# A change to a kernel

A Trainium2 kernel in Tile. Each change is traced through the code before it is run; then its result is given, and at the end why.

## The inputs

From the reference program:

~~~python
D_MODEL = 1024
BATCH = 1
SEQ = 256
DEPTH = 2
D_MIX = D_MODEL
GLA_HEADS = 4
GLA_DK = 64
GLA_DV = 128
GLA_QK = GLA_HEADS * GLA_DK
GLA_WIDTH = GLA_HEADS * GLA_DV
GLA_LOWRANK = 16
GLA_TAU = 16.0
GLA_CHUNK = 64
SSD_HEADS = 8
SSD_HEADDIM = 64
SSD_WIDTH = SSD_HEADS * SSD_HEADDIM
SSD_GROUPS = 2
SSD_STATE = 64
SSD_BC = SSD_GROUPS * SSD_STATE
SSD_CONV = 4
SSD_CONV_DIM = SSD_WIDTH + 2 * SSD_BC
SSD_CHUNK = 128
D_FF = 3584
N_EXPERTS = 8
TOP_K = 2
EPS = 1e-6
IN_SIZES = (GLA_QK, GLA_QK, GLA_WIDTH, GLA_WIDTH, GLA_LOWRANK,
            SSD_WIDTH, SSD_WIDTH, SSD_BC, SSD_BC, SSD_HEADS)
IN_SPLITS = [int(s) for s in np.cumsum(IN_SIZES)[:-1]]
D_IN_PROJ = int(sum(IN_SIZES))
kernel_name = "hybrid_gla_ssd_adaln_moe_trunk"
~~~

The reference program's inputs, by name, type and shape:

~~~text
x: float32 [1, 256, 1024]
c: float32 [1, 1024]
ada_w: float32 [2, 1024, 6144]
ada_b: float32 [2, 6144]
norm1_w: float32 [2, 1024]
w_in: float32 [2, 1024, 2840]
gla_a_w: float32 [2, 16, 256]
gla_a_b: float32 [2, 256]
gla_norm_w: float32 [2, 128]
conv_w: float32 [2, 4, 768]
conv_b: float32 [2, 768]
dt_bias: float32 [2, 8]
a_log: float32 [2, 8]
d_skip: float32 [2, 8]
ssd_norm_w: float32 [2, 512]
w_out: float32 [2, 1024, 1024]
norm2_w: float32 [2, 1024]
ffn_w_gate: float32 [1, 1024, 3584]
ffn_w_up: float32 [1, 1024, 3584]
ffn_w_down: float32 [1, 3584, 1024]
router_w: float32 [1, 1024, 8]
moe_w_gate: float32 [1, 8, 1024, 3584]
moe_w_up: float32 [1, 8, 1024, 3584]
moe_w_down: float32 [1, 8, 3584, 1024]
final_norm_w: float32 [1024]
~~~

## The kernel

This version passes the check below. Parts that the changes do not touch are left out, as marked.

~~~python
from collections import deque
from contextlib import ExitStack
import concourse.bass as bass
import concourse.tile as tile
from concourse import mybir
from concourse._compat import with_exitstack
F = mybir.dt.float32
R = mybir.dt.float32r
BF = mybir.dt.bfloat16
I32 = mybir.dt.int32
U32 = mybir.dt.uint32
AF = mybir.ActivationFunctionType
OP = mybir.AluOpType
AX = mybir.AxisListType
P = 128
# ... lines 16 to 18 left out
FF = 3584
FC = 512
NFC = FF // FC
NE = 8
# ... lines 23 to 29 left out
HALF = P // 2
# ... lines 31 to 43 left out
def trunk(ctx: ExitStack, tc: tile.TileContext, a: dict, out: bass.AP):
    nc = tc.nc
    pe, dve, act, pool, sp = nc.tensor, nc.vector, nc.scalar, nc.gpsimd, nc.sync
    const = ctx.enter_context(tc.tile_pool(name="const", bufs=1))
    wpool = ctx.enter_context(tc.tile_pool(name="wpool", bufs=NH))
    main = ctx.enter_context(tc.tile_pool(name="main", bufs=1))
# ... lines 50 to 52 left out
    def nm(s):
        uid[0] += 1
        return f"{s}_{uid[0]}"
    def ps_mm():
        return psum.tile([P, 512], F, name=nm("mm"), tag="mm", bufs=3)
    def ps_t():
        return psum.tile([P, 512], F, name=nm("pt"), tag="t", bufs=1)
# ... lines 60 to 71 left out
    debts, slots, inuse = deque(), deque(f"s{i}" for i in range(NH)), deque()
# ... lines 73 to 85 left out
        held = {taken[i] for i in raws}
# ... lines 87 to 97 left out
    def free_order(tags):
# ... lines 99 to 101 left out
        return sorted(tags, key=lambda g: last[g])
    def pump():
        n = len(raws)
        while n < len(extra) and state["dma"] < len(plan):
            i = state["dma"]
            kind, what, shape = plan[i]
            state["dma"] += 1
            if kind == "bar":
                continue
            if kind == "ada":
                l, j, k = what
                view = a["ada_w"][l, k * 256:(k + 1) * 256, j * D:(j + 1) * D].rearrange("(k p) n -> p k n", p=P)
            elif kind == "adah":
# ... lines 115 to 123 left out
            if i > 9 and late:
                late.popleft()()
# ... lines 126 to 131 left out
    def split_half(r, shape, i):
        n = shape[0] // 2
        src = r[:, i * n:(i + 1) * n]
# ... lines 135 to 143 left out
        act.activation(h, src, AF.Copy)
        dve.tensor_tensor(lo, src, h.bitcast(F), op=OP.subtract)
        return i * n, n, h, lo
    def split_whole(r, shape):
        n = shape[0] // 2
        (g0, h), (g1, lo) = slot(shape), slot(shape)
        act.activation(h, r, AF.Copy)
# ... lines 151 to 172 left out
    def fill(limit=99):
        while limit and (slots or state["spare"]) and state["next"] < len(plan):
            i = state["next"]
            kind, what, shape = plan[i]
            if kind == "bar":
# ... lines 178 to 181 left out
            if kind == "w":
# ... lines 183 to 201 left out
            elif kind == "ada" and state["debt"]:
                debts.append([what, i, 0])
                state["next"] += 1
                continue
            elif kind == "ada":
                ada_sum(*what, r)
            else:
                ada_half_sum(*what, r)
            state["next"] += 1
            used(i)
            pump()
    def lows(n=99):
        while put_off and n:
            n -= 1
            put_off.popleft()()
            put_off.popleft()()
    def pass_bar(limit=99):
        assert plan[state["next"]][0] == "bar"
        state["next"] += 1
        pump()
        fill(limit)
    def w_next():
        if state["lazy"] and not state["hold"]:
            fill()
        return ready.popleft()
    def w_done(more=True):
        slots.extend(inuse.popleft())
        if later:
            finalize()
        tick()
        if more and not state["lazy"] and not state["hold"]:
            fill()
    first = main.tile([P, 512], F, name="first", tag="rt", bufs=2)
    prow, brow, c_rows, jp = first[:102, 0:P], first[:96, P:256], first[:DK, 256:384], first[:, 384:512].bitcast(I32)
    sp.dma_start(c_rows, a["c"].rearrange("b (k p) -> (b k) p", p=P))
    x = main.tile([P, 2, D], F, name="x")
    pool.iota(jp, pattern=[[1, P]], base=0, channel_multiplier=-1)
    ident = const.tile([P, P], F, name="ident")
    dve.tensor_scalar(ident, jp, 0.0, None, op0=OP.is_equal)
    mhalf = const.tile([P, 8], F, name="mhalf")
    pool.memset(mhalf, -0.5)
    euler = const.tile([P, 2], F, name="euler")
    pool.memset(euler, 2.718281828459045)
    ones = const.tile([P, 1], F, name="ones")
    pool.memset(ones, 1.0)
    dtb = const.tile([P, 3, NL, 8], F, name="dtb")
    gaw = const.tile([P, NL, 256], F, name="gaw", tag="gaw")[:25]
    pool.memset(gaw, 0.0)
    rw = const.tile([P, DK, NE], F, name="rw")
    sw = const.tile([P, NL, DK, 24], F, name="sw", tag="sw")
    def load_x():
        for t in range(2):
            sp.dma_start(x[:, t, :], a["x"][0, t * P:(t + 1) * P, :])
    def small_loads():
        act.dma_start(brow, a["ada_b"].rearrange("l (s p) -> (l s) p", p=P))
        r0 = 0
        for name, n in (("norm1_w", 16), ("norm2_w", 16), ("gla_norm_w", 2), ("ssd_norm_w", 8), ("conv_b", 12)):
            act.dma_start(prow[r0:r0 + n, :], a[name].rearrange("l (k p) -> (l k) p", p=P))
            r0 += n
        act.dma_start(prow[r0:r0 + 48, :], a["conv_w"].rearrange("l w (k p) -> (l w k) p", p=P))
    small_loads()
    late = deque()
    def load_late(dst, src):
        late.append(lambda: sp.dma_start(dst, src))
    def load_sw(l):
        load_late(sw[:, l, :, 0:16], a["w_in"][l, :, 1536:1552].rearrange("(k p) n -> p k n", p=P))
        load_late(sw[:, l, :, 16:24], a["w_in"][l, :, 2832:2840].rearrange("(k p) n -> p k n", p=P))
    load_sw(0)
    for i, name in enumerate(("dt_bias", "a_log", "d_skip")):
        load_late(dtb[:, i], dram(a[name], 0, [[0, P], [8, NL], [1, 8]]))
    load_late(gaw[0:16], a["gla_a_w"].rearrange("l r d -> r l d"))
    load_late(gaw[24:25], a["gla_a_b"].rearrange("l (o d) -> o l d", o=1))
    load_sw(1)
    load_late(rw, a["router_w"][0].rearrange("(k p) e -> p k e", p=P))
    s_col = const.tile([P, DK], F, name="s_col")
    negA = const.tile([P, NL, 8], F, name="negA")
    pcol = const.tile([P, 102], F, name="pcol")
    bcol = const.tile([P, 2, 6, DK], F, name="bcol")
    mods = const.tile([P, NL, 6, DK], F, name="mods")
    msum = const.tile([P, NL, 6, DK], F, name="msum")
# ... lines 282 to 290 stand in the diff
    def pc(base, l, per, k):
        i = base + l * per + k
        return pcol[:, i:i + 1]
    def make_cols():
        p = ps_mm()
        pe.transpose(p[:, :102], prow, ident[:102, :102])
        pe.transpose(p[:, 128:224], brow, ident[:96, :96])
        act.activation(pcol, p[:, :102], AF.Copy)
        act.activation(bcol.rearrange("p l j k -> p (l j k)"), p[:, 128:224], AF.Copy)
    wide = {}
    accs = big("ada", [2, 2, 512])
    n_acc = [0]
    def ada_acc():
        n_acc[0] ^= 1
        return accs[:, n_acc[0]]
    def mult_add(acc, w, k):
        if k == 0:
            dve.tensor_scalar(acc, w, s_col[:, k:k + 1], None, op0=OP.mult)
        else:
            dve.scalar_tensor_tensor(acc, w, s_col[:, k:k + 1], acc, op0=OP.mult, op1=OP.add)
    def finalize():
        what = later.popleft()
        if what:
            ada_cols(*what)
            if what[2]:
                sums.popleft()
    def finalize_one():
        while later and not later[0]:
            later.popleft()
        if later:
            finalize()
    def ada_cols(l, j, hf):
        ks = slice(4 * hf, 4 * hf + 4)
        p = ps_t()
        for k in range(4):
            pe.transpose(p[:, k * P:(k + 1) * P], wide[l, j][:, hf, k * P:(k + 1) * P], ident)
        junk = main.tile([P, 512], F, name=nm("rt"), tag="rt", bufs=2)
        for k in range(4):
            act.activation(junk[:, k * P:(k + 1) * P], p[:, k * P:(k + 1) * P], AF.Copy,
                           accum_out=msum[:, l, j, 4 * hf + k:4 * hf + k + 1])
        dve.tensor_tensor(mods[:, l, j, ks], msum[:, l, j, ks], bcol[:, l, j, ks], op=OP.add)
    def ada_half_sum(l, j, hf, i, r):
        if (l, j) not in wide:
            wide[l, j] = ada_acc()
        for kk in range(4):
            mult_add(wide[l, j][:, hf], r[:, kk], 4 * i + kk)
    def ada_half_colsum(l, j, hf, p):
        for k in range(4):
            pe.matmul(p[:, k:k + 1], wide[l, j][:, hf, k * P:(k + 1) * P], ones, start=True, stop=True)
    def ada_half_cols(l, hf, p, mid=lambda: None):
        ks = slice(4 * hf, 4 * hf + 4)
        ada_half_colsum(l, 0, hf, p[:, 0:4])
        mid()
        dve.tensor_tensor(mods[:, l, 0:2, ks], p[:, 0:8].rearrange("p (j k) -> p j k", j=2), bcol[:, l, 0:2, ks],
                          op=OP.add)
    def ada_sum(l, j, i, r, kks=(0, 1)):
        if i == 0 and kks[0] == 0:
            ada_need(l, j - 2)
            wide[l, j] = ada_acc()
        acc = wide[l, j].rearrange("p h n -> p (h n)")
        for kk in kks:
            mult_add(acc, r[:, kk], 2 * i + kk)
        if i == 3 and kks[-1] == 1:
            sums.append(6 * l + j)
            later.extend([None] * 4 + [(l, j, 0), (l, j, 1)])
    def ada_need(l, j):
        while debts and 6 * debts[0][0][0] + debts[0][0][1] <= 6 * l + j:
            pay(1)
        while sums and sums[0] <= 6 * l + j:
            finalize()
    def mm3(ps, xh, xl, wh, wl, start, stop):
        pe.matmul(ps, xh, wh, start=start, stop=False)
        pe.matmul(ps, xl, wh, start=False, stop=False)
        pe.matmul(ps, xh, wl, start=False, stop=stop)
    def new_row():
        return main.tile([P, D], F, name=nm("row"), tag="row", bufs=1)
    def row_half(row, col, hf, p):
        for k in range(4):
            kk = hf * 4 + k
            pe.matmul(p[:, k * P:(k + 1) * P], col[:, kk:kk + 1].to_broadcast([P, P]), ident, start=True, stop=True)
        act.activation(row[:, hf * 512:(hf + 1) * 512], p, AF.Copy)
    def row_bcast(col):
        row = new_row()
        for hf in range(2):
            row_half(row, col, hf, ps_mm())
# ... lines 376 to 401 left out
    def scaled(eng, tmp, src, scale, shift):
        for k in range(len(scale)):
            if eng is act and shift is None:
                act.activation(tmp[:, k], src[:, k], AF.Copy, scale=scale[k])
            elif eng is act:
                act.activation(tmp[:, k], src[:, k], AF.Identity, scale=scale[k], bias=shift[k])
            elif shift is None:
                dve.tensor_scalar(tmp[:, k], src[:, k], scale[k], None, op0=OP.mult)
            else:
                dve.tensor_scalar(tmp[:, k], src[:, k], scale[k], shift[k], op0=OP.mult, op1=OP.add)
    def split_tmp(src, scale):
        return main.tile([P, len(scale), src.shape[-1]], F, name=nm("sct"), tag="rt", bufs=2)
    def split_cols(dst_h, dst_l, src, scale, shift=None, eng=dve):
        tmp = split_tmp(src, scale)
        scaled(act, tmp, src, scale, shift)
        (dve.tensor_copy if eng is dve else lambda o, i: act.activation(o, i, AF.Copy))(dst_h, tmp)
        dve.tensor_tensor(dst_l, tmp, dst_h.bitcast(F), op=OP.subtract)
    def split_pair(a0, a1, mid=None):
# ... lines 420 to 424 left out
        for i in range(2):
            act.activation((a0, a1)[i][0], tmps[i], AF.Copy)
# ... lines 427 to 430 left out
        h = main.tile([P, DK, 256], R, name=nm("hTh"), tag="hTh")
# ... lines 432 to 439 left out
    def transpose4(src, hf, p):
        for k in range(4):
            kk = 4 * hf + k
            pe.transpose(p[:, k * P:(k + 1) * P], src[:, kk * P:(kk + 1) * P], ident)
# ... lines 444 to 454 left out
    def down_part(ys, t, xT, part, first, last, hfs=(0, 1)):
        k, wh, wl = part
        for hf in hfs:
            hs = slice(hf * 512, (hf + 1) * 512)
            mm3(ys[t][hf], xT[0][:, k, halves_of(t)], xT[1][:, k, halves_of(t)], wh[:, 0, hs], wl[:, 0, hs],
# ... lines 460 to 467 left out
    def handoff(ys, row, xT, k0s, norm, t0_work):
# ... lines 469 to 475 left out
        for hf in range(2):
            for i, part in enumerate(parts):
                down_part(ys, 0, xT, part, False, i == 3, (hf,))
            finalize_one()
            residual(ys[0], row, 0, hf)
# ... lines 481 to 483 left out
        for i, part in enumerate(parts):
            down_part(ys, 1, xT, part, False, i == 3, (0,))
# ... lines 486 to 491 left out
        residual(ys[1], row, 1, 0)
        for i, part in enumerate(parts):
            down_part(ys, 1, xT, part, False, i == 3, (1,))
# ... lines 495 to 498 left out
            if i == 1:
                pv = [norm_T(0, 0, dg0, ps_t()), norm_T(0, 1, dg0, ps_mm())]
        hT = new_hT()
        norm_split(pv, hT, 0, ams, sh)
        residual(ys[1], row, 1, 1)
# ... lines 504 to 514 left out
    am = const.tile([P, DK], F, name="am")
    rwa = const.tile([P, DK, NE], F, name="rwa")
    cst = const.tile([P, NE], F, name="cst")
    def router_consts():
        dve.scalar_tensor_tensor(am, mods[:, 1, 4], 1.0, pcol[:, 24:32], op0=OP.add, op1=OP.mult)
        dve.tensor_tensor(rwa, rw, am[:, :, None].to_broadcast([P, DK, NE]), op=OP.mult)
        p = ps_t()
# ... lines 522 to 526 left out
    def tok_part(ps, hT, t, part, base=0):
        k0, n, wh, wl = part
        for k in range(n):
            kk = base + k0 + k
            mm3(ps, hT[0][:, kk, halves_of(t)], hT[1][:, kk, halves_of(t)], wh[:, k], wl[:, k], kk == 0, kk == 7)
    def quarters(pss):
        return [p[:, h * 256:(h + 1) * 256] for p in pss for h in range(2)]
    def col_part(pss, hT, part, base=0, shared=False):
        k0, n, wh, wl = part
        for ct, ps in enumerate(pss):
            cs = slice(ct * P, (ct + 1) * P)
            for k in range(n):
                kk = base + k0 + k
                mm3(ps, wh[:, k, cs], wl[:, k, cs], hT[0][:, kk], hT[1][:, kk],
                    kk == 0 and not (shared and ct % 2), kk == 7 and not (shared and ct % 2 == 0))
    def first_t0(pss, held):
        def go(hT, mid):
            pss.extend([ps_mm(), ps_mm()])
# ... lines 545 to 561 left out
    def zeroed(mp):
# ... lines 563 to 569 left out
        pool.tensor_copy(alrT[0:1, 0:1], btri[0:1, 0:1])
# ... lines 571 to 577 left out
    def mixer(l, mp, zs, hT, pz, held):
        swh = mp.tile([P, DK, 24], R, name=nm("swh"), tag="swh")
        swl = mp.tile([P, DK, 24], R, name=nm("swl"), tag="swl")
        def small_split():
            act.activation(swh, sw[:, l], AF.Copy)
# ... lines 583 to 598 left out
        def x_done():
            for j in range(2):
                act.activation(xin[:, 2 * j:2 * j + 2, 3:259], px[j].rearrange("p (c t) -> p c t", c=2), AF.Copy)
        px, pq = None, []
        if l == 0:
# ... lines 604 to 611 left out
            def norm_half(i, pv):
                am = norm_cols(0, 0, 1, i)
                args = []
                for j in range(2):
                    k0 = 4 * i + 2 * j
                    args.append((hT[0][:, k0:k0 + 2], hT[1][:, k0:k0 + 2], pv[j],
# ... lines 618 to 621 left out
                split_pair(*args)
# ... lines 623 to 631 left out
            pc_ = ps_t()
# ... lines 633 to 635 left out
            pz.extend([ps_mm(), ps_mm()])
# ... lines 637 to 643 left out
            pc_ = ps_t()
            ada_half_colsum(0, 1, 1, pc_[:, 4:8])
            shared_part(pq, 0)
            pv = [norm_x(1, 0, ps_mm())]
            ada_half_cols(0, 1, pc_)
            pv.append(norm_x(1, 1, ps_t()))
# ... lines 650 to 658 left out
        psw = ps_t()
# ... lines 660 to 662 left out
        for t in range(2):
            act.activation(sz[:, t], pz[t], AF.Silu)
# ... lines 665 to 667 left out
        def delta():
            p = ps_t()
# ... lines 670 to 688 left out
        act.activation(xin[:, 4:6, 3:259], pbc.rearrange("p (c t) -> p c t", c=2), AF.Copy)
# ... lines 690 to 698 left out
        act.activation(xc[:, 0:4], xc[:, 0:4], AF.Silu)
        act.activation(xc[:, 4:6], xc[:, 4:6], AF.Silu)
# ... lines 701 to 703 left out
        pl = ps_t()
# ... lines 705 to 719 left out
        for j in range(2):
            act.activation(qkT[:, 2 * j:2 * j + 2].rearrange("p c t -> p (c t)"), pq[j], AF.Copy)
# ... lines 722 to 725 left out
        def x_tok(t, p):
            for ct in range(4):
                pe.transpose(p[:, ct * P:(ct + 1) * P], xc[:, ct, halves_of(t)], ident)
            act.activation(xtok[:, t], p, AF.Copy)
# ... lines 730 to 732 left out
        def v_part(ps, base):
            part = w_next()
            for t in range(2):
                tok_part(ps[t], hT, t, part, base)
            w_done()
        ees = []
        def decay(t, pcb):
            pcb = [q.rearrange("p (h i) -> p h i", h=4) for q in pcb]
            for h in range(8):
                pe.matmul(pcb[h // 4][:, h % 4], dta[:, t, h:h + 1].to_broadcast([P, P]), tri, start=True, stop=True)
            if t == 0:
                both = big("q4", [2, 8, P])
                ees.extend((both[:, 0], both[:, 1]))
# ... lines 746 to 754 left out
        def masked(t):
            gm = mp.tile([P, 2, P], F, name=nm("gm"), tag="gm", bufs=1)
            dve.tensor_tensor(gm, pGv[:, t], tri[:, None, :].to_broadcast([P, 2, P]), op=OP.mult)
# ... lines 758 to 761 left out
        pv = [ps_mm(), ps_mm()]
# ... lines 763 to 769 left out
        pb = ps_mm()
        pbv = pb.rearrange("p (d t) -> p d t", d=2)
        for dt_ in range(2):
            for t in range(2):
                pe.matmul(pbv[:, dt_, halves_of(t)], la[:, t, halves_of(dt_)], btri, start=True, stop=True)
        pcum = ps_t()
        pe.matmul(pcum[:, :16], tri, dta.rearrange("p t h -> p (t h)"), start=True, stop=True)
        x_tok(1, xp[1])
        blast = mp.tile([P, 2, 4], F, name=nm("bl"), tag="bl")
        act.activation(blast, pbv[:, :, 63::64], AF.Copy)
        cum = mp.tile([P, 2, 8], F, name=nm("cum"), tag="cum")
        act.activation(cum, pcum[:, :16].rearrange("p (t h) -> p t h", t=2), AF.Copy)
# ... lines 782 to 817 left out
        pG = ps_mm()
# ... lines 819 to 824 left out
        for t in range(2):
            act.activation(v[:, t], pv[t], AF.Copy)
        point(l, 4)
        pg = [ps_mm(), ps_mm()]
        mg = big("xm", [2, D])
        def contrib(c, p):
# ... lines 831 to 833 left out
            for dt_ in range(2):
                for b in range(2):
                    ps_ = slice(b * 64, (b + 1) * 64)
                    src = p[ps_, dt_ * 256 + b * P:dt_ * 256 + (b + 1) * P]
                    dst = s_pad[c][ps_, 2 * dt_ + b, :]
                    if c == 0:
                        dve.tensor_copy(dst, src)
                    else:
                        dve.scalar_tensor_tensor(dst, s_pad[c - 1][ps_, 2 * dt_ + b, :],
                                                 eb[ps_, dt_, c * 64 + 63:c * 64 + 64], src,
# ... lines 844 to 881 left out
        p = ps_t()
# ... lines 883 to 886 left out
        for c in range(3):
            o = (c % 2) * 64
            act.activation(ktt[o:o + 64, c, :], p[o:o + 64, (c // 2) * 256:(c // 2 + 1) * 256], AF.Copy)
# ... lines 890 to 892 left out
        p = ps_t()
# ... lines 894 to 903 left out
        pst = ps_t()
        pe.matmul(pst, btok, xdl, start=True, stop=True)
        for g in range(2):
            ps_ = slice(g * 64, (g + 1) * 64)
            act.activation(s_ssd[ps_, g * 256:(g + 1) * 256], pst[ps_, g * 256:(g + 1) * 256], AF.Copy)
# ... lines 909 to 916 left out
        pyi = ps_mm()
# ... lines 918 to 930 left out
        for t in range(2):
            act.activation(sg[:, t], pg[t], AF.Silu)
        point(l, 5)
        mT = new_hT()
        def merged_T(t, k0):
            ts_ = halves_of(t)
            cols = [pc(34, l, 4, k) if k0 else pc(32, l, 1, 0) for k in range(4)]
            split_cols(mT[0][:, k0:k0 + 4, ts_], mT[1][:, k0:k0 + 4, ts_], transpose4(mg[:, t], k0 // 4, ps_mm()),
# ... lines 939 to 946 left out
        py = [ps_pair(), ps_pair()]
# ... lines 948 to 958 left out
    def down(ys, c, ths, mid=None):
        for i in range(4):
            k, n, wh, wl = w_next()
            for t in range(len(ys)):
                down_part(ys, t, ths, (2 * (i // 2) + k, wh, wl), c == 0 and i == 0, False)
# ... lines 964 to 968 left out
    def new_th(fp, width, bufs=1):
        th = fp.tile([P, 4, width], R, name=nm("fth"), tag="fth", bufs=bufs)
        tl = fp.tile([P, 4, width], R, name=nm("ftl"), tag="ftl", bufs=bufs)
        return th, tl
    def halves_tiles():
        return (main.tile([P, 512], R, name=nm("yh"), tag="rt", bufs=2),
                main.tile([P, 640], R, name=nm("yl"), tag="xn", bufs=2)[:, :512])
    def transp(h, ths, t, ps=ps_t):
        pv = transpose4(h, 0, ps())
        act.activation(ths[0][:, :, halves_of(t)], pv, AF.Copy)
        dve.tensor_tensor(ths[1][:, :, halves_of(t)], pv, ths[0][:, :, halves_of(t)].bitcast(F), op=OP.subtract)
    def tok_product(hT, nt):
        pss = [ps_mm() for _ in range(nt)]
        for i in range(4):
            part = w_next()
            for t in range(nt):
                tok_part(pss[t], hT, t, part, 4 * (i // 2))
            w_done(i < 3)
        return pss
    def silu(fp, pss):
        s = fp.tile([P, len(pss), FC], F, name=nm("fsg"), tag="fsg", bufs=2)
        for i, p in enumerate(pss):
            act.activation(s[:, i], p, AF.Silu)
        fill()
        return s
    def gated(s, pss):
        for i, p in enumerate(pss):
            dve.tensor_tensor(s[:, i], p, s[:, i], op=OP.mult)
        fill()
    def dense(fp, hT, ys, first, at):
        def col_product():
            pss = [ps_mm(), ps_mm()]
            for i in range(4):
                col_part(quarters(pss), hT, w_next(), 4 * (i // 2), shared=True)
                w_done(i < 3)
            return pss
        pg, held = first
        first_rest(pg, held, hT)
        s0 = silu(fp, pg)
        gated(s0, tok_product(hT, 2))
        ths = None
        for c in range(1, NFC):
            s = silu(fp, col_product())
            at(c)
            if c == 1:
                ths = new_th(fp, 256, 2)
                for t in range(2):
                    transp(s0[:, t], ths, t, (ps_t, ps_mm)[t])
            gated(s, col_product())
            nxt = new_th(fp, 256, 2)
            sv = s.rearrange("p i (k t) -> p (i k) t", k=2)
            act.activation(nxt[0], sv, AF.Copy)
            dve.tensor_tensor(nxt[1], sv, nxt[0].bitcast(F), op=OP.subtract)
            down(ys, c - 1, ths)
            ths = nxt
        return ths
    def modal(narrow, body):
        if narrow is None:
            body(False)
        else:
            with tc.If(narrow == 1) as cmp:
                body(True)
            with cmp.Else():
                body(False)
    def mm_slots(dsts, nar):
        for ps, xs, wh, _, start, _ in dsts:
            if nar:
                pe.matmul(ps, xs[:, 0:HALF].rearrange("p s two -> p (s two)"), wh, start=start, stop=False)
            else:
                pe.matmul(ps, xs[:, :, 0], wh, start=start, stop=False)
                pe.matmul(ps, xs[:, :, 1], wh, start=False, stop=False)
        for ps, xs, _, wl, _, stop in dsts:
            both = xs[:, 0:HALF].rearrange("p s two -> p (s two)")
            pe.matmul(ps, both if nar else xs[:, :, 0], wl, start=False, stop=stop)
    def whole(more=True):
        parts = [w_next(), w_next()]
        def done():
            w_done(False)
            w_done(more)
        return parts, done
    def moe_order(experts):
        prev = None
        for e in experts:
            for c in range(NFC):
                for kind in "GU":
                    for i in range(2):
                        yield kind, e, c, i
                if prev:
                    for i in range(2):
                        yield ("D",) + prev + (i,)
                prev = (e, c)
# ... lines 1060 to 1073 stand in the diff
                if nar:
                    pe.matmul(p[:, ks], src[:, ks], fold, start=True, stop=True)
                else:
                    pe.transpose(p[:, ks], src[:, ks], ident)
            return p
        def blocks(t, nar):
# ... lines 1080 to 1109 stand in the diff
                ops[e] = operand(e)
            X, narrow, _ = ops[e]
            if kind in "GU" and not i:
                ps[(kind,) + key] = ps_mm()
            if (kind, c, i) == ("D", 0, 0):
                ys[e] = ps_pair()
            parts, done = whole()
            dsts = []
            for k0, m, wh, wl in parts:
                for k in range(m):
                    if kind in "GU":
                        kk = 4 * i + k0 + k
                        dsts.append((ps[(kind,) + key], X[:, kk], wh[:, k], wl[:, k], kk == 0, kk == 7))
                    elif kind == "L":
                        dsts.append((ys[e][i], th[key][:, k0 + k], wh[:, k], wl[:, k], False, k0 + k == 3))
                    else:
                        kk = 2 * i + k0 + k
                        for hf in range(2):
# ... lines 1128 to 1146 stand in the diff
                at(e, c, "GU".index(kind) * 2 + i, ys)
            elif kind == "D":
                e1, c1 = (e, c + 1) if c + 1 < NFC else (experts[experts.index(e) + 1], 0)
                at(e1, c1, 4 + i, ys)
            else:
                at(e, NFC, i, ys)
        assert not due
        return ys[experts[-1]]
    def glu_items(wg, wu, wd, each=None):
        def down(c):
            for i in range(2):
                f0 = c * FC + i * 256
                w_item(wd[f0:f0 + 256, :].rearrange("(k p) n -> p k n", p=P), [2, D])
                if each:
                    each()
        for c in range(NFC):
            for w in (wg, wu):
                for i in range(2):
                    w_item(w[i * 512:(i + 1) * 512, c * FC:(c + 1) * FC].rearrange("(k p) n -> p k n", p=P), [4, FC])
                    if each:
                        each()
            if c:
                down(c - 1)
        down(NFC - 1)
    def moe_items(experts, index=lambda e: e):
        wg, wu, wd = a["moe_w_gate"][0], a["moe_w_up"][0], a["moe_w_down"][0]
        def item(kind, e, c, i):
            f0 = c * FC
            if kind in "GU":
                w, r, n = wg if kind == "G" else wu, slice(i * 512, (i + 1) * 512), slice(f0, f0 + FC)
            elif kind == "D":
                w, r, n = wd, slice(f0 + i * 256, f0 + (i + 1) * 256), slice(0, D)
            else:
                w, r, n = wd, slice(f0, f0 + FC), slice(i * 512, (i + 1) * 512)
            def view():
                return w[bass.ds(index(e), 1), r, n].rearrange("o (k p) n -> p (o k) n", p=P)
            w_item(view, [2, D] if kind == "D" else [4, FC])
        for t in moe_order(experts):
            item(*t)
    def moe(mo, ys, row, mT):
        l = 1
        for tag in MOE_TAGS + MOE_SLOTS:
            pools[tag] = mo
        lg = mo.tile([P, 2, 8], F, name="lg")
        mx = mo.tile([P, 2, 8], F, name="mx")
        ix = mo.tile([P, 2, 8], U32, name="ix")
        ixf = mo.tile([P, 2, 8], F, name="ixf")
        oh = mo.tile([P, 2, 2, 8], F, name="oh")
        pr = mo.tile([P, 2, 2], F, name="pr")
# ... lines 1196 to 1203 stand in the diff
        strib = mo.tile([P, P], BF, name="strib")
        pool.tensor_tensor(strib, tri, ident, op=OP.subtract)
        onesb = mo.tile([P, P], BF, name="onesb")
# ... lines 1207 to 1215 stand in the diff
        dve.scalar_tensor_tensor(fold, fold, 1.0, pm2[:, 0], op0=OP.is_le, op1=OP.mult)
        few = mo.tile([P, NE], I32, name="few")
        turns = mo.tile([P, 4, 2], F, name="turns")
        pool.iota(turns[:, :, 0], pattern=[[1, 4]], base=0, channel_multiplier=0, allow_small_or_imprecise_dtypes=True)
        pool.iota(turns[:, :, 1], pattern=[[-1, 4]], base=7, channel_multiplier=0, allow_small_or_imprecise_dtypes=True)
        key = mo.tile([P, NE], F, name="key")
        pick = mo.tile([P, NE, NE], F, name="pick")
        info = mo.tile([P, 8, NE], F, name="info")
        order = mo.tile([P, 8, NE], F, name="order")
        ids = mo.tile([P, 2, NE], I32, name="ids")
        lend(*MOE_TAGS)
        xT = big("xm", [DK, 256])
        def stat_T(t, hf, p):
            pv = transpose4(x[:, t], hf, p)
            ks = slice(4 * hf, 4 * hf + 4)
            act.activation(xT[:, ks, halves_of(t)], pv, AF.Copy)
        def logits(t, p, hf):
            for kk in range(4 * hf, 4 * hf + 4):
                pe.matmul(p[:, 0:8], xT[:, kk, halves_of(t)], rwa[:, kk], start=kk == 0, stop=kk == 7)
        def choose(t, p, r):
            dve.scalar_tensor_tensor(lg[:, t], p[:, 0:8], r, cst, op0=OP.mult, op1=OP.add)
            dve.max(mx[:, t], lg[:, t])
            dve.max_index(ix[:, t], mx[:, t], lg[:, t])
            dve.tensor_copy(ixf[:, t], ix[:, t])
            dve.tensor_tensor(oh[:, t], iota_s[:, None, :8].to_broadcast([P, 2, 8]),
                              ixf[:, t, 0:2, None].to_broadcast([P, 2, 8]), op=OP.is_equal)
            dve.tensor_tensor(mb[:, t], oh[:, t, 0], oh[:, t, 1], op=OP.add)
        parts = last_parts((0, 2))
        state["hold"] = True
        sq0, fin0, _ = row_stats(0)
        sq1, fin1, _ = row_stats(1)
        for hf in range(2):
            for i, part in enumerate(parts):
                down_part(ys, 0, mT, part, False, i == 3, (hf,))
            residual(ys[0], row, 0, hf)
            sq0(hf)
        r0 = fin0()
        for i, part in enumerate(parts):
            down_part(ys, 1, mT, part, False, i == 3, (0,))
        residual(ys[1], row, 1, 0)
        sq1(0)
        pl = [ps_mm(), ps_mm()]
        for i, part in enumerate(parts):
            down_part(ys, 1, mT, part, False, i == 3, (1,))
            w_done()
            if i == 1:
                stat_T(0, 0, ps_t())
                stat_T(0, 1, ps_mm())
        lend("hTl")
        tp = ps_pair()
        stat_T(1, 0, tp[0])
        for hf in range(2):
            logits(0, pl[0], hf)
        logits(1, pl[1], 0)
        residual(ys[1], row, 1, 1)
        slots.extend(MOE_SLOTS)
        turn_over(*[taken[i] for i in sorted(raws)[:MOE_TURNED]])
        assert state["part"] is None
        state["wide"] = state["apart"] = True
        fill(1)
        stat_T(1, 1, tp[1])
        sq1(1)
        g2 = new_row()
        row_half(g2, mods[:, l, 5], 0, ps_mm())
        choose(0, pl[0], r0)
        logits(1, pl[1], 1)
        row_half(g2, mods[:, l, 5], 1, ps_y(turn[0]))
        r1 = fin1()
        choose(1, pl[1], r1)
        lend("xm")
        pp = ps_mm()
        pe.matmul(pp[:, 0:8], strib, mb[:, 0], start=True, stop=True)
        pe.matmul(pp[:, 8:16], strib, mb[:, 1], start=True, stop=False)
        pe.matmul(pp[:, 8:16], onesb, mb[:, 0], start=False, stop=True)
        pe.matmul(pp[:, 16:24], onesb, mb[:, 0], start=True, stop=False)
# ... lines 1291 to 1303 stand in the diff
            dve.reciprocal(pr[:, :, 0:1], pr[:, :, 0:1])
            dve.tensor_tensor(pr[:, :, 1:2], pr[:, :, 1:2], pr[:, :, 0:1], op=OP.mult)
            for t in range(2):
                dve.tensor_scalar(gates[:, t], oh[:, t, 0], pr[:, t, 0:1], None, op0=OP.mult)
                dve.scalar_tensor_tensor(gates[:, t], oh[:, t, 1], pr[:, t, 1:2], gates[:, t], op0=OP.mult, op1=OP.add)
        xg = []
        pTs = const.tile([P, 2, 2, P], R, name="pTs", tag="gaw")
        pm_ = const.tile([P, NL * DK * 24], F, name="pm", tag="sw")[:, :2 * P].rearrange("p (t s) -> p t s", t=2)
        def load_fnw():
            w = big("hTh", [2, D])[:, 0]
            pool.dma_start(w, dram(a["final_norm_w"], 0, [[0, P], [1, D]]))
            return w
        arranged = [False]
        def columns(i):
            if arranged[0] and i:
                return [order[:, q:q + 2, i] for q in (0, 2, 4)]
            return [c[:, :, i] for c in (pos, mr, gates)]
        def arrange():
            iota_e = iota_s[:, :NE]
            for t in range(2):
                dve.tensor_copy(info[:, t], pos[:, t])
                dve.tensor_copy(info[:, 2 + t], mr[:, t])
                dve.tensor_copy(info[:, 4 + t], gates[:, t])
            dve.tensor_copy(info[:, 6], cnt)
            dve.tensor_copy(info[:, 7], iota_e)
            dve.scalar_tensor_tensor(key, cnt, float(NE), iota_e, op0=OP.mult, op1=OP.add)
            dve.memset(key[:, 0:1], -1.0)
            dve.tensor_tensor(pick, key[:, None, :].to_broadcast([P, NE, NE]),
                              key[:, :, None].to_broadcast([P, NE, NE]), op=OP.is_lt)
            dve.tensor_reduce(key, pick, axis=AX.X, op=OP.add)
            dve.tensor_tensor(pick, key[:, None, :].to_broadcast([P, NE, NE]),
                              turns.rearrange("p a b -> p (a b)")[:, :, None].to_broadcast([P, NE, NE]), op=OP.is_equal)
            picked = main.tile([P, 512], F, name=nm("rt"), tag="rt", bufs=2).rearrange("p (q i e) -> p q i e", q=8, i=NE)
            dve.tensor_tensor(picked, pick[:, None].to_broadcast([P, 8, NE, NE]),
                              info[:, :, None, :].to_broadcast([P, 8, NE, NE]), op=OP.mult)
            dve.tensor_reduce(order, picked, axis=AX.X, op=OP.add)
            dve.tensor_scalar(ids[:, 0], order[:, 6], float(HALF), None, op0=OP.is_le)
            dve.tensor_copy(ids[:, 1], order[:, 7])
        def slot_map(e, base):
            pm = pm_
            pos, mr = columns(e)[:2]
            if base:
                sl = mo.tile([P, 2], F, name=nm("sl"), tag="sl", bufs=2)
                dve.tensor_scalar(sl, pos, float(-base), None, op0=OP.add)
            for t in range(2):
                dve.tensor_scalar(pm[:, t], iota_s, (sl if base else pos)[:, t:t + 1], mr[:, t:t + 1],
                                  op0=OP.is_equal, op1=OP.mult)
            return pm
        def pairs(e):
            pos, mr = columns(e)[:2]
            for t in range(2):
                dve.tensor_scalar(pm2[:, t], iota_h, pos[:, t:t + 1], mr[:, t:t + 1], op0=OP.is_equal, op1=OP.mult)
        def gather(pm, hf, ps):
            p = ps()
            for k in range(4):
                kk = hf * 4 + k
                for t in range(2):
                    pe.matmul(p[:, k * P:(k + 1) * P], x[:, t, kk * P:(kk + 1) * P], pm[:, t], start=t == 0, stop=t == 1)
            return (p.rearrange("p (k s) -> p k s", k=4), [am[:, 4 * hf + k:4 * hf + k + 1] for k in range(4)],
                    [shc[:, 4 * hf + k:4 * hf + k + 1] for k in range(4)])
        def gathered(e, hf):
            ks = slice(4 * hf, 4 * hf + 4)
            if len(xg) < 2 and e % 2 == len(xg):
                xg.append(big(("hTh", "hTl")[e % 2], [DK, P, 2], R))
            return xg[e % 2][:, ks, :, 0], xg[e % 2][:, ks, :, 1]
        def slots_T(e, pm, ps=ps_t, narrow=None):
            pT = pTs[:, e % 2]
            p = ps()
            def body(nar):
                for t in range(2):
                    pe.transpose(p[:, t * P:(t + 1) * P], (pm2 if nar else pm)[:, t], ident)
            modal(narrow, body)
            act.activation(pT, p[:, :256].rearrange("p (t s) -> p t s", t=2), AF.Sign)
            return pT
        def y_split(y, hf, row=None):
            src = y[hf]
            if row is not None:
                src = mo.tile([P, 512], F, name=nm("ys"), tag="gs")
                dve.tensor_tensor(src, y[hf], row[:, hf * 512:(hf + 1) * 512], op=OP.mult)
            yh, yl = halves_tiles()
            act.activation(yh, src, AF.Copy)
            dve.tensor_tensor(yl, src, yh.bitcast(F), op=OP.subtract)
            return yh, yl
        def combine(e, pT, yhl, hf, first, dst, ps=ps_mm):
            hs = slice(hf * 512, (hf + 1) * 512)
            for t in range(2):
                p = ps()
# ... lines 1391 to 1400 left out
        def finisher(fnw):
# ... lines 1402 to 1409 left out
            def write():
# ... lines 1411 to 1418 left out
                for t in range(2):
                    if t:
                        act.activation(xf[:, t], xf[:, t], AF.Copy, scale=rs[t])
# ... lines 1422 to 1428 left out
        split_pair(*[gathered(0, hf) + gather(pm, hf, ps) for hf, ps in enumerate((ps_t, ps_mm))])
# ... lines 1430 to 1436 left out
        narrow = {0: is_narrow(0)}
# ... lines 1438 to 1441 left out
        def split_slots(e, hf):
            dst, (src, scale, shift) = gathered(e, hf), gather(m["pm"], hf, free)
            def body(nar):
                w = HALF if nar else P
                split_cols(*[d[:, :, :w] for d in dst], src[:, :, :w], scale, shift, act)
            modal(narrow[e][1], body)
        def at(e, c, t, ys):
            nonlocal acc, fnw
            where = (c, t)
            if e == 0:
# ... lines 1452 to 1457 left out
                if where == (2, 3):
                    pT[0] = slots_T(0, pm, free, narrow[0][0])
# ... lines 1460 to 1468 left out
            else:
                if where == (0, 5):
                    m["y"][0] = y_split(ys[e - 1], 0)
                if where == (1, 0):
                    m["y"][1] = y_split(ys[e - 1], 1)
# ... lines 1474 to 1479 left out
            if e < NE - 1:
                if where == (3, 1):
                    narrow[e + 1] = is_narrow(e + 1)
# ... lines 1483 to 1486 left out
                if where == (4, 3):
                    pT[e + 1] = slots_T(e + 1, m["pm"], free, narrow[e + 1][0])
# ... lines 1489 to 1498 left out
            elif where == (NFC, 0):
                m["y"][0] = y_split(ys[e], 0, g2)
        acc = fnw = None
        y = run_experts(mo, list(range(NE)), lambda e: (xg[e % 2],) + narrow[e], fold, at)
        extra.remove("xm")
        sq, write = finisher(fnw)
        y1 = mo.tile([P, 512], F, name=nm("ys"), tag="us")
# ... lines 1506 to 1512 left out
        with tc.If(over > 0):
            xg.clear()
            arranged[0] = False
            for e in range(NE):
                pm = slot_map(e, P)
                for hf in range(2):
                    split_cols(*gathered(e, hf), *gather(pm, hf, ps_mm))
# ... lines 1520 to 1525 left out
                y = run_experts(mo, [e], lambda e: (xg[e % 2], None, None), fold, lambda *_: None)
# ... lines 1527 to 1587 left out
    with tc.tile_pool(name="mix0", bufs=1) as mp:
# ... lines 1589 to 1600 left out
        py, g1, mT = mixer(0, mp, zs, None, [], [])
    with tc.tile_pool(name="ffn", bufs=1) as fp:
        pools["spare"] = fp
        pss, held = [], []
        hT = handoff(py, g1, mT, (0, 2), (0, 16, 4, 3), first_t0(pss, held))
        ys = [ps_pair(), ps_pair()]
        g2 = [None]
        def at(c):
            if c == NFC - 1:
                g2[0] = row_bcast(mods[:, 0, 5])
        ths = dense(fp, hT, ys, (pss, held), at)
# ... lines 1612 to 1614 left out
        pz, held = [], []
        hT = handoff(ys, g2[0], ths, (0, 2), (1, 0, 1, 0), first_t0(pz, held))
    with tc.tile_pool(name="mix1", bufs=1) as mp:
        py, g1, mT = mixer(1, mp, zeroed(mp)[1](), hT, pz, held)
    with tc.tile_pool(name="moe", bufs=1) as mo:
# ... lines 1620 to 1623 left out
def kernel(**inputs):
# ... lines 1625 to 1629 left out
    for name in _INS:
        v = np.ascontiguousarray(inputs[name])
        arrays["in_" + name] = v
        aps[name] = nc.dram_tensor("in_" + name, v.shape, mybir.dt.from_np(v.dtype), kind="ExternalInput").ap()
    o = nc.dram_tensor("out_0", (1, 256, D), F, kind="ExternalOutput").ap()
# ... lines 1635 to 1638 left out
~~~

## The check

Each version is built for the chip and then run in the instruction-level simulator with its race detector on. The run must end, and the outputs must be finite and agree with the reference within bounds. A version can fail by a data race, a semaphore race, a deadlock, NaN or inf, wrong values, a read of memory that it has not written, or a refusal by the build. The simulator fills memory that was never written with NaN and refuses most reads of bytes that still belong to an earlier tile. Tile gives a tile its slot at its first write; tiles of one tag take their slots in the order in which the code first writes them, while other ready work may be reordered; a deadlock over slots is found when the kernel is built.

## Change 1, to the kernel above

~~~diff
--- before.py
+++ after.py
@@ -282,9 +282,9 @@
     pt = ps_t()
     pe.transpose(pt[:, :DK], c_rows, ident[:DK, :DK])
     act.activation(s_col, pt[:, :DK], AF.Silu)
-    tri = const.tile([P, P], F, name="tri")
+    tri = const.tile([P, P], F, name="tri", tag="tri")
     dve.tensor_scalar(tri, jp, 0.0, None, op0=OP.is_ge)
-    btri = const.tile([P, P], F, name="btri")
+    btri = const.tile([P, P], F, name="btri", tag="btri")
     dve.tensor_scalar(btri, jp, 0.0, 1.0 / 16.0, op0=OP.is_ge, op1=OP.mult)
     dve.memset(btri[0:64, 64:128], 0.0)
     bmask = btri.bitcast(I32)
@@ -1060,14 +1060,12 @@
         for i in range(2):
             yield ("L",) + prev + (i,)
     def run_experts(mo, experts, operand, fold, at):
-        gs, us, sil, th, ys, ops = {}, {}, {}, {}, {}, {}
+        gs, gw, us, sil, hid, th, ys, ops = {}, {}, {}, {}, {}, {}, {}, {}
         due, ps = {}, {}
         order = list(moe_order(experts))
         where = {t: n for n, t in enumerate(order)}
-        def copied(tag, p):
-            out = mo.tile([P, FC], F, name=nm(tag), tag=tag)
-            act.activation(out, p, AF.Copy)
-            return out
+        def rows(tag):
+            return mo.tile([P, FC], F, name=nm(tag), tag=tag)
         def folded(src, nar, p):
             for k in range(4):
                 ks = slice(k * P, (k + 1) * P)
@@ -1080,30 +1078,41 @@
             return t.rearrange("p (k t) -> p k t", k=4)[:, :, :HALF if nar else P]
         def put(n, f, *args):
             due.setdefault(n, []).append((f, args))
-        def copy(kind, key):
-            (gs if kind == "G" else us)[key] = copied("gs" if kind == "G" else "us", ps.pop((kind,) + key))
-        def gate(key):
-            src, p = gs.pop(key), ps_t()
-            s = sil[key] = mo.tile([P, FC], F, name=nm("fsg"), tag="fsg")
+        def gate_rows(key):
+            p = ps.pop(("G",) + key)
+            g, w = gs[key], gw[key] = rows("gs"), rows("gw")
+            return lambda nar: act.activation(g if nar else w, p, AF.Copy if nar else AF.Silu)
+        def up_rows(key):
+            p, t = ps.pop(("U",) + key), rows("us")
+            us[key] = t
+            src, q = gs.pop(key), ps_t()
+            s = sil[key] = mo.tile([P, 4, HALF], F, name=nm("fsg"), tag="fsg")
             def body(nar):
-                folded(src, nar, p)
-                act.activation(blocks(s, nar), blocks(p, nar), AF.Silu)
-            modal(ops[key[0]][2], body)
+                act.activation(t, p, AF.Copy)
+                if nar:
+                    folded(src, nar, q)
+                    act.activation(s, blocks(q, nar), AF.Silu)
+            return body
         def hidden(key):
-            src, p, s = us.pop(key), ps_mm(), sil[key]
+            src, s, w = us.pop(key), sil[key], gw[key]
+            p = hid[key] = ps_mm()
             def body(nar):
-                folded(src, nar, p)
-                sv = blocks(s, nar)
-                dve.tensor_tensor(sv, blocks(p, nar), sv, op=OP.mult)
-            modal(ops[key[0]][2], body)
+                if nar:
+                    folded(src, nar, p)
+                    dve.tensor_tensor(s, blocks(p, nar), s, op=OP.mult)
+                else:
+                    dve.tensor_tensor(w, w, src, op=OP.mult)
+            return body
         def parted(key):
             t = th[key] = mo.tile([P, 4, P, 2], R, name=nm("fth"), tag="fth", bufs=2)
-            s = sil.pop(key)
+            s, p, w = sil.pop(key), hid.pop(key), gw.pop(key)
             def body(nar):
-                sv, tv = blocks(s, nar), t[:, :, :HALF if nar else P]
+                if not nar:
+                    folded(w, nar, p)
+                sv, tv = s if nar else blocks(p, nar), t[:, :, :HALF if nar else P]
                 act.activation(tv[:, :, :, 0], sv, AF.Copy)
                 dve.tensor_tensor(tv[:, :, :, 1], sv, tv[:, :, :, 0].bitcast(F), op=OP.subtract)
-            modal(ops[key[0]][2], body)
+            return body
         for n, (kind, e, c, i) in enumerate(order):
             key = (e, c)
             if (kind, c, i) == ("G", 0, 0):
@@ -1128,19 +1137,27 @@
                             hs = slice(hf * 512, (hf + 1) * 512)
                             dsts.append((ys[e][hf], th[key][:, kk], wh[:, k, hs], wl[:, k, hs], c == 0 and kk == 0,
                                          c == NFC - 1 and kk == 3))
-            modal(narrow, lambda nar: mm_slots(dsts, nar))
             late = key >= LATE_SPLITS
-            if not late:
-                done()
             if kind in "GU" and i:
-                put(n, copy, kind, key)
+                put(n, gate_rows if kind == "G" else up_rows, key)
             if (kind, i) == ("U", 1):
-                lag = 1 if key == (experts[-1], NFC - 1) else 2
-                put(n, gate, key)
+                lag = 1 if key in ((experts[0], 0), (experts[-1], NFC - 1)) else 2
                 put(n + lag, hidden, key)
                 put(n + lag + 1, parted, key)
-            for f, args in due.pop(n, ()):
-                f(*args)
+            steps = due.pop(n, ())
+            here = [f(*args) for f, args in steps if late and args[0][0] == e]
+            if here:
+                def both(nar):
+                    mm_slots(dsts, nar)
+                    for f in here:
+                        f(nar)
+                modal(ops[e][2], both)
+            else:
+                modal(narrow, lambda nar: mm_slots(dsts, nar))
+                if not late:
+                    done()
+                for f, args in steps:
+                    modal(ops[args[0][0]][2], f(*args))
             if late:
                 done()
             if kind in "GU":
@@ -1196,8 +1213,8 @@
         mr = mo.tile([P, 2, 8], F, name="mr")
         mb = mo.tile([P, 2, 8], BF, name="mb")
         gates = mo.tile([P, 2, 8], F, name="gates")
-        pos = mo.tile([P, 2, 8], F, name="pos")
-        cnt = mo.tile([P, 8], F, name="cnt")
+        poscnt = mo.tile([P, 24], F, name="poscnt")
+        pos, cnt = poscnt[:, 0:16].rearrange("p (t e) -> p t e", t=2), poscnt[:, 16:24]
         cmx = mo.tile([P, 1], F, name="cmx")
         cmi = mo.tile([P, 1], I32, name="cmi")
         shc = mods[:, l, 3]
@@ -1207,9 +1224,9 @@
         pool.memset(onesb, 1.0)
         iota_s = mo.tile([P, P], F, name="iota_s")
         pool.iota(iota_s, pattern=[[1, P]], base=0, channel_multiplier=0, allow_small_or_imprecise_dtypes=True)
-        iota_h = mo.tile([P, P], F, name="iota_h")
+        iota_h = const.tile([P, P], F, name="iota_h", tag="btri")
         pool.iota(iota_h, pattern=[[1, HALF], [0, 2]], base=0, channel_multiplier=0, allow_small_or_imprecise_dtypes=True)
-        fold = mo.tile([P, P], F, name="fold")
+        fold = const.tile([P, P], F, name="fold", tag="tri")
         pool.iota(fold, pattern=[[-2, P]], base=0, channel_multiplier=1, allow_small_or_imprecise_dtypes=True)
         pm2 = mo.tile([P, 2, P], F, name="pm2")
         dve.tensor_scalar(pm2[:, 0], fold, 0.0, None, op0=OP.is_ge)
@@ -1291,13 +1308,12 @@
         pe.matmul(pp[:, 16:24], onesb, mb[:, 1], start=False, stop=True)
         for t, r in enumerate((r0, r1)):
             dve.tensor_scalar(mr[:, t], mb[:, t], r, None, op0=OP.mult)
-        dve.tensor_copy(pos, pp[:, 0:16].rearrange("p (t e) -> p t e", t=2))
+        dve.tensor_copy(poscnt, pp[:, 0:24])
         dve.tensor_scalar(few, pp[:, 16:24], float(HALF), None, op0=OP.is_le)
         def second_weights():
             dve.tensor_tensor(pr[:, :, 0], mx[:, :, 1], mx[:, :, 0], op=OP.subtract)
             pool.tensor_tensor(pr[:, :, 1], euler, pr[:, :, 0], op=OP.pow)
         def make_gates():
-            dve.tensor_copy(cnt, pp[:, 16:24])
             dve.tensor_reduce(cmx, cnt, axis=AX.X, op=OP.max)
             dve.tensor_scalar(cmi, cmx, float(-P), 0.0, op0=OP.add, op1=OP.max)
             dve.tensor_scalar(pr[:, :, 0:1], pr[:, :, 1:2], 1.0, None, op0=OP.add)
~~~

### Trace

1. The diff, in order.
- `tri` and `btri` in `const` get explicit tags.
- `run_experts` gains `gw` and `hid`, and `copied` becomes `rows`.
- `copy` and `gate` become `gate_rows` and `up_rows`. `hidden` and `parted` now return bodies. `fsg` shrinks to [P,4,64], tag "gw" is new, and the `hid` bank from `ps_mm` lives across two steps.
- The driver adds lag 1 for the first key and fuses `mm_slots` with late steps under `ops[e][2]`.
- `pos` and `cnt` become views of `poscnt`.
- `iota_h` and `fold` move to `const` under tags "btri" and "tri".
- One copy of `pp[:, 0:24]` replaces two.

2. Does `fold` overwrite `tri` while it is needed? The printed readers of `tri` are `decay`, `masked` and `pcum`, all in the mixers, and `pool.tensor_tensor(strib, tri, ident...)`, which is written before the `fold` iota. `btri` is read in `pbv`, by `alrT` and through `bmask`, whose printed setup is also before `moe`. A single buffer makes the new tile's first write wait for every accessor of the old tile. Those accessors are mixer work and `strib`, and none of them depends on `fold` or `iota_h`, so no cycle forms. Parts of lines 1391 to 1587 are left out; no printed line of `moe` reads `btri`, or reads `tri` after `strib`. Pool writing behind its own read of `tri` stays on matching partitions, so each core touches only its own share.

3. Shapes of the moved tiles: [P,P] fp32 in both cases, 512 bytes, the same as the old occupants. Bytes in `mo`: `gw` adds 2048, `fsg` drops from 2048 to 1024, and `iota_h` and `fold` leave with 1024. The net is 0, `poscnt` included (96 bytes against 64 plus 32). Space does not grow.

4. Order of steps for the first expert: G0=0, G1=1, U0=2, U1=3, then for c=1 G0=4, G1=5, U0=6, U1=7, D0=8, D1=9.
- Key (0,0): `gate_rows` at 1, `up_rows` at 3, `hidden` at 4, `parted` at 5.
- Key (0,1): `gate_rows` also at 5. `parted` was put into `due[5]` at n=3 and `gate_rows` at n=5, so `parted` runs first and `gw` is free for the next write.
- With lag 2, `parted` would have fallen at 6, after `gw` of the next key. The new lag avoids that.

5. Middle key: U1=n, D0=n+1, D1=n+2 (`hidden`), next G0=n+3 (`parted`), next G1=n+4 (`gate_rows`). `gw` is written at n-2, multiplied at n+2, transposed at n+3 and rewritten at n+4. `gs` is written at n-2, read at n and rewritten at n+4. `us` goes from n to n+2, and `fsg` from n to n+3. Each single slot is dead before its successor is written.

6. Last key: U1=n, D0=n+1 (`hidden`), D1=n+2 (`parted`), L0=n+3 reads `th`. This is in time. `y_split` later takes tag "gs", whose last tile was read at `up_rows`.

7. Does each branch read only what it wrote? Narrow: `g` gets Copy of p, `folded(src, nar, q)` reads g, `s` gets Silu of the first 64 columns of each block, `hidden` folds `us` and multiplies into `s`, and `parted` reads `s`. Wide: `w` gets Silu(p), `t` gets U, `dve.tensor_tensor(w, w, src...)` forms the product, and `parted` transposes `w` into p and reads `blocks(p, nar)`. The selector must be the same at all four steps: they use `ops[args[0][0]][2]`, or `ops[e][2]` with `args[0][0] == e`, so it is the same register for one expert. `w` is never read in the narrow branch, nor `g` in the wide one.

8. Arithmetic: Silu before the transpose equals Silu after it, since it is elementwise. In narrow mode the Silu still follows the fold, because there `g` holds the products of the split halves in separate rows, which the fold has yet to add. `s` [P,4,64] matches `blocks(q, True)`. In `parted`, `tv` is [P,4,128] against `blocks(p, False)` [P,4,128], or [P,4,64] against `s`.

9. Operand legality: `parted` in the wide branch has VectorE read one PSUM tensor and one SBUF tensor. The Trainium skill's PSUM page allows at most one tensor input from PSUM, so this is legal. ScalarE reads of PSUM are legal too. The transposes and fold matmuls write 128 columns each at `start=True`; nothing accumulates, so a cleared bank bit does no harm.

10. PSUM slots: tag mm has three. `hid` is held from `hidden` to `parted`. At n+3 the G bank is also live, giving two, with one left for `at`. At n=4 to 5 of the first expert the same two are live. The tag-t tile `q` is used only inside `up_rows`. In the no-register form (`None`), `hid` is first written in `parted` after the G bank, and slots follow first writes, so creation order does not matter. The body of `free` is left out.

11. Does `both` drop steps? `here` keeps only those with `args[0][0] == e`, so a mixed list would lose one. Lists of two arise only at n=5 of a first expert, where both belong to the same expert. Across experts, `parted` of (e,6) stands alone at G0 of e+1, and `hidden` of (e+1,0) stands alone at D1 of (e,6). In both, `here` is empty and the else arm runs everything. None is lost.

12. Engines under `ops[e][2]`: the removed `gate` and `hidden` bodies used PE, ScalarE and VectorE under this same selector, and `both` uses the same three. The matmuls under it choose the same mode as under `narrow`, both entries coming from `is_narrow(e)`, whose body is left out. `done()` still follows the late steps and precedes the others.

13. Is a tile that no instruction touches a fault? In the overflow path `g`, `q` and `s` are created and never accessed. They take no slot, since a slot comes with the first write, and nothing reads them.

14. `poscnt`: `pp` columns 0:24 are all written by the matmuls before the copy. `pos` is 0:16 as (t e), the old order; `cnt` is 16:24, now ready before `make_gates`, and `few` still reads `pp` directly.

15. Weighing: no step ended in a fault. The riskiest new access is `gw`, written in one arm and read in later modal blocks in the wide arm. It is closed by the shared `ops[e][2]` and by the first-key lag of 1. Second is the reuse of `tri`, closed by `strib` standing before `fold`. The remaining doubt is unseen late readers of `tri` or `btri` and tiles first written in only one arm. The forecast is a pass.

Verdict before the run: it passes the check (chance of passing: 77 in 100).

### Result

The version passed the check. It also gave the right result on a Trainium2 chip.

## Why change 1 passed

A near version deadlocked:

~~~text
DeadlockException: Deadlock detected!
Tile hTh_2234_16349 (needed by I-16350, InstDMACopy from kernel.py::1330) is waiting for a slot of tag 'hTh' of pool 'main' (bufs=1); all of that tag's slots are held by hTh_666_5118.
Tile gw_704_5375 (needed by I-5376, BassTileConditionalBlock from kernel.py::1029) is waiting for a slot of tag 'gw' of pool 'moe' (bufs=1); all of that tag's slots are held by gw_685_5241.
Tile xm_712_5451 (needed by I-5452, InstDMACopy from kernel.py::126) is waiting for a slot of tag 'xm' of pool 'main' (bufs=1); all of that tag's slots are held by xm_673_5156.
[cut]
~~~

From that version to this one:

~~~diff
--- before.py
+++ after.py
@@ -1142,5 +1142,5 @@
                 put(n, gate_rows if kind == "G" else up_rows, key)
             if (kind, i) == ("U", 1):
-                lag = 1 if key == (experts[-1], NFC - 1) else 2
+                lag = 1 if key in ((experts[0], 0), (experts[-1], NFC - 1)) else 2
                 put(n + lag, hidden, key)
                 put(n + lag + 1, parted, key)
~~~

The tightest place is tag `gw`: pool `moe` has `bufs=1`, and `rows` passes no other count. In the wide arm a key's `gw` tile lives from `gate_rows` until `parted` transposes it. The first expert's first block has no D items behind it, so the items run U1(0,0)=3, G0(0,1)=4, G1(0,1)=5.

With lag 2, `hidden` falls at 5 and `parted` at 6. `due[5]` then holds `hidden` followed by `gate_rows` of (0,1), whose conditional block writes a new `gw` tile while (0,0) is still to be read at 6. This is the second wait in the near version's report: `gw_704_5375`, needed by a `BassTileConditionalBlock`, waits for a slot of tag 'gw' that `gw_685_5241` holds. The message names no keys; that these are (0,1) and (0,0) follows from the schedule and from the repair, whose one changed line alters only the lag of the first key. The `hTh` and `xm` waits are other tiles in the same report.

`lag = 1 if key in ((experts[0], 0), (experts[-1], NFC - 1)) else 2` puts `hidden` at 4 and `parted` at 5. `parted` was put at n=3 and `gate_rows` at n=5, so the read comes first. For later keys, D0 and D1 move the next G1 to n+4, after `parted` at n+3. The rule comes from the code and the message: in a one-slot tag, where `manual_schedule` fixes the engines' order, the last use must be issued before the next tile's first write.

The trace in hindsight. The forecast was right. Step 4 decided it: it counted `parted` at 5 ahead of `gate_rows` at 5 and noted that with lag 2 it "would have fallen at 6", which is the near version's fault. Step 5 covers the middle keys and step 6 the last. Step 12 took both selectors from `is_narrow`, whose body is left out, and step 2 had only the printed readers of `tri` and `btri`; step 10 left `free` open. The pass in the simulator and the right result on the chip settle these doubts for the test's inputs. Whether those inputs entered `tc.If(over > 0)` is not shown.

To carry over. When a change keeps a one-slot tile alive over more items of a software-pipelined schedule, list the item numbers of its last read and of the next tile's first write, above all in the first block, where the fill items of the steady pattern are missing.
